# A change to a kernel

A Trainium2 kernel in Tile for eight cores. Each change is traced through the code before it is run; then its result is given, and at the end why.

## The inputs

From the reference program:

~~~python
D_MODEL = 1024
BATCH = 1
SEQ = 1024
DEPTH = 1
N_MIXERS = 2
EXPAND = 2
D_INNER = EXPAND * D_MODEL
SSD_HEAD_DIM = 64
SSD_HEADS = D_INNER // SSD_HEAD_DIM
SSD_GROUPS = 8
SSD_STATE = 128
SSD_CONV = 5
SSD_CHUNK = 128
CONV_DIM = D_INNER + 2 * SSD_GROUPS * SSD_STATE
SSD_IN = D_INNER + CONV_DIM + 2 * SSD_HEADS
POOL_WINDOWS = (2, 4, 8, 16)
POOL_GROUPS = len(POOL_WINDOWS)
POOL_GROUP_DIM = D_INNER // POOL_GROUPS
POOL_IN = 2 * D_INNER
EPS = 1e-6
DT_MIN = 1e-3
DT_MAX = 1e-1
kernel_name = "bidir_ssd_pool_hybrid"
_drawn_inputs = setup_float32
def setup_float32(seed: int = 0) -> dict:
    key = jax.random.key(0)
    ks = jax.random.split(key, 20)
    n_ssd = len(range(0, DEPTH, N_MIXERS))
    n_pool = DEPTH - n_ssd
    f32 = jnp.float32
    x = jax.random.normal(ks[0], (BATCH, SEQ, D_MODEL), f32)
    norm_w = 1.0 + 0.02 * jax.random.normal(ks[1], (DEPTH, D_MODEL), f32)
    ssd_w_in = jax.random.normal(ks[2], (n_ssd, D_MODEL, SSD_IN), f32) * D_MODEL ** -0.5
    ssd_conv_w = jax.random.normal(ks[3], (n_ssd, SSD_CONV, CONV_DIM), f32) * SSD_CONV ** -0.5
    ssd_conv_b = 0.02 * jax.random.normal(ks[4], (n_ssd, CONV_DIM), f32)
    dt0 = jnp.exp(jax.random.uniform(ks[5], (n_ssd, 2, SSD_HEADS), f32,
                                     math.log(DT_MIN), math.log(DT_MAX)))
    ssd_dt_bias = dt0 + jnp.log(-jnp.expm1(-dt0))
    ssd_a_log = jnp.log(jax.random.uniform(ks[6], (n_ssd, 2, SSD_HEADS), f32, 1.0, 16.0))
    ssd_d = 1.0 + 0.1 * jax.random.normal(ks[7], (n_ssd, SSD_HEADS), f32)
    ssd_norm_w = 1.0 + 0.02 * jax.random.normal(ks[8], (n_ssd, D_INNER), f32)
    ssd_w_out = jax.random.normal(ks[9], (n_ssd, D_INNER, D_MODEL), f32) * D_INNER ** -0.5
    pool_w_in = jax.random.normal(ks[10], (n_pool, D_MODEL, POOL_IN), f32) * D_MODEL ** -0.5
    pool_mix_w = jax.random.normal(ks[11], (n_pool, POOL_GROUPS, POOL_GROUP_DIM, POOL_GROUP_DIM),
                                   f32) * POOL_GROUP_DIM ** -0.5
    pool_scale = 1.0 + 0.1 * jax.random.normal(ks[12], (n_pool, D_INNER), f32)
    pool_w_out = jax.random.normal(ks[13], (n_pool, D_INNER, D_MODEL), f32) * D_INNER ** -0.5
    final_norm_w = 1.0 + 0.02 * jax.random.normal(ks[14], (D_MODEL,), f32)
    return {"x": x, "norm_w": norm_w,
            "ssd_w_in": ssd_w_in, "ssd_conv_w": ssd_conv_w, "ssd_conv_b": ssd_conv_b,
            "ssd_dt_bias": ssd_dt_bias, "ssd_a_log": ssd_a_log, "ssd_d": ssd_d,
            "ssd_norm_w": ssd_norm_w, "ssd_w_out": ssd_w_out,
            "pool_w_in": pool_w_in, "pool_mix_w": pool_mix_w, "pool_scale": pool_scale,
            "pool_w_out": pool_w_out, "final_norm_w": final_norm_w}
def setup_float32(seed=0):
    import zlib
    import numpy as np
    out = dict(_drawn_inputs(seed))
    spreads = {}
    factors = {}
    for name, (base, spread) in spreads.items():
        noise = np.random.default_rng([zlib.crc32(name.encode()), seed]).standard_normal(out[name].shape)
        drawn = base * np.exp(spread * noise) if base else spread * noise
        out[name] = __import__('jax').numpy.asarray(drawn.astype(out[name].dtype))
    for name, factor in factors.items():
        out[name] = (out[name] * factor).astype(out[name].dtype)
    return out
def setup_inputs():
    return {k: jnp.asarray(v).astype(jnp.bfloat16) for k, v in setup_float32(0).items()}
~~~

## The kernel

This version passes the check below.

~~~python
from concourse import mybir
import concourse.bass as bass
ALL = ("core_a", "core_b", "hbm")
BF = mybir.dt.bfloat16
F32 = mybir.dt.float32
AF = mybir.ActivationFunctionType
OP = mybir.AluOpType
EPS = 1e-6
GROUPS = [list(range(8))]
def input_shard_spec():
    return {
        "ssd_w_out": (None, None, ALL),
        "ssd_d": (None, ALL),
        "ssd_dt_bias": (None, None, ALL),
        "ssd_a_log": (None, None, ALL),
    }
def kernel(tc, ins, outs):
    nc = tc.nc
    V, G, S, T, SP = nc.vector, nc.gpsimd, nc.scalar, nc.tensor, nc.sync
    x, win, wout = ins["x"], ins["ssd_w_in"], ins["ssd_w_out"]
    convw, convb = ins["ssd_conv_w"], ins["ssd_conv_b"]
    out = outs[0]
    LNEXP = "natural_log_exp_and_others"
    order = [3, 4, 2, 5, 1, 6, 0, 7]
    forder = [0, 7, 1, 6, 2, 5, 3, 4]
    ck = lambda c: slice(128 * c, 128 * c + 128)
    with (
        tc.sbuf_pool(name="const", bufs=1) as cp,
        tc.sbuf_pool(name="big", bufs=1) as bp,
        tc.sbuf_pool(name="work", bufs=3) as wp,
        tc.sbuf_pool(name="rep", bufs=3) as rp,
        tc.sbuf_pool(name="row", bufs=2) as qp,
        tc.psum_pool(name="psA", bufs=5) as pA,
        tc.psum_pool(name="psC", bufs=3) as pC,
        tc.manual_schedule(),
    ):
        ident = cp.tile([128, 128], BF, name="ident")
        masks = cp.tile([128, 2, 128], BF, name="masks")
        smask = cp.tile([128, 2, 128], BF, name="smask")
        ones = cp.tile([128, 128], BF, name="ones")
        epst = cp.tile([128, 1], F32, name="epst")
        nrm = cp.tile([8, 128], BF, name="nrm")
        snrm = cp.tile([16, 128], BF, name="snrm")
        prm = cp.tile([6, 4, 128], BF, name="prm")
        dtb = cp.tile([128, 8], BF, name="dtb")
        alog = cp.tile([128, 8], BF, name="alog")
        drow = cp.tile([128, 4], BF, name="drow")
        xT = bp.tile([128, 8, 1024], BF, name="xT", tag="xT")
        xTn = bp.tile([128, 8, 1024], BF, name="xTn", tag="xTn")
        Wbc = bp.tile([128, 8, 2, 128], BF, name="Wbc", tag="Wbc")
        Wx = bp.tile([128, 8, 256], BF, name="Wx", tag="Wx")
        Wz = bp.tile([128, 8, 256], BF, name="Wz", tag="Wz")
        Wdt64 = bp.tile([128, 8, 2, 32], BF, name="Wdt64")
        Wdt = bp.tile([128, 8, 2, 4], BF, name="Wdt")
        xres = bp.tile([128, 8, 128], BF, name="xres")
        wo = bp.tile([128, 16, 128], BF, name="wo")
        fnw = bp.tile([128, 1024], BF, name="fnw")
        def xload(eng, k):
            eng.dma_start(out=xT[:, k, :], in_=x[0, :, ck(k)], transpose=True)
        V.memset(ones[:], 1.0)
        V.memset(epst[:], EPS)
        def tri(dst, op, pat, mult):
            G.affine_select(out=dst, in_=ones[:], pattern=[[pat, 128]], compare_op=op, fill=0.0,
                            base=0, channel_multiplier=mult)
        wv_ = win[0].rearrange("(k p) c -> p k c", p=128)
        wbc_ = win[0, :, 4096:6144].rearrange("(k p) (b c) -> p k b c", p=128, b=2)
        S.preload_act_table_set(LNEXP)
        for k in range(8):
            xload(SP, k)
        pid_g = G.partition_id()
        G.dma_start(out=nrm[0:8, :], in_=ins["norm_w"][0].rearrange("(k p) -> k p", p=128))
        def wbcload(k0, k1):
            for j in range(2):
                G.dma_start(out=Wbc[:, k0:k1, j], in_=wbc_[:, k0:k1, j, bass.ds(pid_g * 128, 128)])
        wbcload(0, 2)
        tri(ident[:], OP.is_equal, -1, 1)
        wbcload(2, 8)
        G.dma_start(out=Wdt64[:], in_=wv_[:, :, 6144:6208].rearrange("p k (d j) -> p k d j", d=2))
        for q, (o, pt, mu) in enumerate(((OP.is_ge, 1, -1), (OP.is_ge, -1, 1))):
            tri(masks[:, q, :], o, pt, mu)
        for q, (o, pt, mu) in enumerate(((OP.is_gt, -1, 1), (OP.is_gt, 1, -1))):
            tri(smask[:, q, :], o, pt, mu)
        pid_s = SP.partition_id()
        SP.dma_start(out=dtb[:], in_=ins["ssd_dt_bias"][0].flatten().unsqueeze(0).to_broadcast([128, 8]))
        SP.dma_start(out=alog[:], in_=ins["ssd_a_log"][0].flatten().unsqueeze(0).to_broadcast([128, 8]))
        SP.dma_start(out=prm[0:5, 0:2, :], in_=convw[0, :, 2048:4096].rearrange("k (b c) -> k b c", b=2)[:, :, bass.ds(pid_s * 128, 128)])
        SP.dma_start(out=prm[0:5, 2:4, :], in_=convw[0, :, bass.ds(pid_s * 256, 256)].rearrange("k (t p) -> k t p", p=128))
        SP.dma_start(out=prm[5:6, 0:2, :], in_=convb[:, 2048:4096].rearrange("k (b c) -> k b c", b=2)[:, :, bass.ds(pid_s * 128, 128)])
        SP.dma_start(out=prm[5:6, 2:4, :], in_=convb[:, bass.ds(pid_s * 256, 256)].rearrange("k (t p) -> k t p", p=128))
        SP.dma_start(out=drow[:], in_=ins["ssd_d"][:].to_broadcast([128, 4]))
        SP.dma_start(out=snrm[:], in_=ins["ssd_norm_w"][0].rearrange("(k p) -> k p", p=128))
        pre = [bp.tile([128, 1028], BF, name=f"pre{t}") for t in range(4)]
        for t in range(4):
            G.memset(pre[t][:, 0:2], 0.0)
            G.memset(pre[t][:, 1026:1028], 0.0)
        nps = pC.tile([128, 8], BF, name="nps", tag="C")
        T.transpose(nps[:], nrm[:], ident[0:8, 0:8])
        ncol = cp.tile([128, 8], F32, name="ncol")
        V.tensor_copy(ncol[:], nps[:])
        G.tensor_copy(Wdt[:], Wdt64[:, :, :, bass.ds(pid_g * 4, 4)])
        G.dma_start(out=Wx[:], in_=wv_[:, :, bass.ds(pid_g * 256 + 2048, 256)])
        G.dma_start(out=Wz[:], in_=wv_[:, :, bass.ds(pid_g * 256, 256)])
        accBC = [pA.tile([128, 512], F32, name=f"accBC{i}", tag="A") for i in range(4)]
        dtps = pC.tile([128, 8, 8], F32, name="dtps", tag="C")
        ssp = pC.tile([128, 8], F32, name="ssp", tag="C")
        pcol = cp.tile([128, 4, 6], F32, name="pcol")
        pcolb = cp.tile([128, 4, 6], BF, name="pcolb")
        dgw = bp.tile([128, 4, 5, 128], BF, name="dgw", tag="dgw")
        aneg = cp.tile([128, 8], F32, name="aneg")
        sqs = {}
        def dtmm(k):
            for c in range(8):
                T.matmul(dtps[:, c, :], xTn[:, k, ck(c)], Wdt[:, k].rearrange("p a b -> p (a b)"),
                         start=(k == 0 and c == 0), stop=(k == 7), skip_group_check=True)
        def ssmm(k):
            for c in range(8):
                T.matmul(ssp[:, c:c + 1], sqs[k][:, ck(c)], ones[:, 0:1],
                         start=(k == 0 and c == 0), stop=(k == 7), skip_group_check=True)
        for k in range(8):
            sqs[k] = qp.tile([128, 1024], BF, name="sq", tag="sq", bufs=3)
            S.activation(sqs[k][:], xT[:, k, :], AF.Square)
            V.tensor_scalar(xTn[:, k, :], xT[:, k, :], ncol[:, k:k + 1], None, OP.mult)
            for t in range(2):
                for h in range(2):
                    T.matmul(accBC[2 * t + h][:], Wbc[:, k, t, :], xTn[:, k, 512 * h:512 * h + 512],
                             start=(k == 0), stop=(k == 7))
            if k >= 1:
                ssmm(k - 1)
            if k >= 4:
                dtmm(k - 4)
        ssmm(7)
        for k in range(4, 8):
            dtmm(k)
        rl = cp.tile([128, 8], F32, name="rl")
        rlb = cp.tile([128, 8], BF, name="rlb")
        S.activation(rl[:], ssp[:], AF.Ln, scale=1.0 / 1024, bias=epst[:])
        S.activation(rl[:], rl[:], AF.Exp, scale=-0.5)
        V.tensor_copy(rlb[:], rl[:])
        def evac_pre(t, h, ps):
            V.tensor_tensor(pre[t][:, 2 + 512 * h:2 + 512 * h + 512], ps[:], rbc[:, 512 * h:512 * h + 512], OP.mult)
        def xproj(t, h):
            a = pA.tile([128, 512], F32, name="accx", tag="A")
            for k in range(8):
                T.matmul(a[:], Wx[:, k, 128 * t:128 * t + 128], xTn[:, k, 512 * h:512 * h + 512],
                         start=(k == 0), stop=(k == 7))
            return a
        v = cp.tile([128, 8, 8], F32, name="v")
        av = cp.tile([128, 8, 8], F32, name="av")
        dt = cp.tile([128, 8, 8], F32, name="dt")
        dA = cp.tile([128, 8, 8], F32, name="dA")
        ahi = cp.tile([128, 8, 8], BF, name="ahi")
        alo = cp.tile([128, 8, 8], BF, name="alo")
        V.tensor_tensor(v[:], dtps[:], rl[:].unsqueeze(2).to_broadcast([128, 8, 8]), OP.mult)
        V.tensor_tensor(v[:], v[:], dtb[:].unsqueeze(1).to_broadcast([128, 8, 8]), OP.add)
        V.scalar_tensor_tensor(av[:], v[:], -1.0, v[:], OP.mult, OP.max)
        S.activation(av[:], av[:], AF.Exp, scale=-1.0)
        S.activation(av[:], av[:], AF.Ln, bias=1.0)
        S.activation(aneg[:], alog[:], AF.Exp)
        V.tensor_scalar(aneg[:], aneg[:], -1.0, None, OP.mult)
        pps = pC.tile([128, 4, 6], BF, name="pps", tag="C")
        for t in range(4):
            T.transpose(pps[:, t, :], prm[:, t, :], ident[0:6, 0:6])
        ax = {0: xproj(0, 0)}
        rbc = bp.tile([128, 1024], F32, name="rbc")
        for h in range(2):
            rps = pC.tile([128, 4, 128], F32, name="rps", tag="C")
            for j in range(4):
                T.matmul(rps[:, j, :], rlb[:, 4 * h + j:4 * h + j + 1].to_broadcast([128, 128]), ident[:], start=True, stop=True)
            S.copy(rbc[:, 512 * h:512 * h + 512], rps[:].rearrange("p a b -> p (a b)"))
        V.scalar_tensor_tensor(dt[:], v[:], 0.0, av[:], OP.max, OP.add)
        V.tensor_tensor(dA[:], dt[:], aneg[:].unsqueeze(1).to_broadcast([128, 8, 8]), OP.mult)
        V.tensor_copy(ahi[:], dA[:])
        V.tensor_tensor(alo[:], dA[:], ahi[:], OP.subtract)
        V.tensor_copy(pcol[:], pps[:])
        V.tensor_copy(pcolb[:], pps[:])
        scol = cp.tile([128, 16], F32, name="scol")
        res = {}
        Ps = {}
        def re_build(c, eng):
            r = rp.tile([128, 2, 4, 128], BF, name="RE", tag="RE" if eng is G else "REv")
            eng.tensor_tensor(r[:], masks[:].unsqueeze(2).to_broadcast([128, 2, 4, 128]),
                              ahi[:, c, :].rearrange("p (d h) -> p d h", d=2).unsqueeze(3).to_broadcast([128, 2, 4, 128]),
                              OP.mult)
            res[c] = r
        def decay(c):
            r = res[c]
            ep = pC.tile([128, 512], F32, name="ep", tag="C")
            T.matmul(ep[:], smask[:, 0, :], r[:, 0].rearrange("p h l -> p (h l)"), start=True, stop=False)
            T.matmul(ep[:], smask[:, 1, :], r[:, 1].rearrange("p h l -> p (h l)"), start=False, stop=True)
            P = bp.tile([128, 4, 128], BF, name=f"P{c}")
            S.activation(P[:].rearrange("p h l -> p (h l)"), ep[:], AF.Exp)
            Ps[c] = P
        smp = pC.tile([128, 192], F32, name="smp", tag="C")
        sme = cp.tile([128, 192], F32, name="sme")
        wv = cp.tile([128, 8, 4, 4], F32, name="wv")
        decx = bp.tile([128, 6, 8, 64], BF, name="decx")
        xs = {}
        def decays():
            for q, (lt, j0) in enumerate(((masks[:, 0, :], 0), (masks[:, 1, :], 4), (smask[:, 0, :], 0), (smask[:, 1, :], 4))):
                o = smp[:, 32 * q:32 * q + 32].rearrange("p (c h) -> p c h", h=4)
                T.matmul(o, lt, ahi[:, :, j0:j0 + 4], start=True, stop=False)
                T.matmul(o, lt, alo[:, :, j0:j0 + 4], start=False, stop=True)
            dco = smp[:, 128:192].rearrange("p (i j) -> p i j", j=8)
            T.matmul(dco[:, :, 0:4], ones[:], ahi[:, :, 0:4], start=True, stop=False)
            T.matmul(dco[:, :, 0:4], ones[:], alo[:, :, 0:4], start=False, stop=True)
            for i in range(8):
                T.matmul(dco[:, i, 4:8], ones[:], ahi[:, 7 - i, 4:8], start=True, stop=False)
                T.matmul(dco[:, i, 4:8], ones[:], alo[:, 7 - i, 4:8], start=False, stop=True)
            S.activation(sme[:], smp[:], AF.Exp)
        def xs_expand(c):
            w_ = bp.tile([128, 4, 4, 64], BF, name=f"xs{c}")
            G.tensor_copy(w_[:], wv[:, c].unsqueeze(3).to_broadcast([128, 4, 4, 64]))
            xs[c] = w_
        def dec_expand(i):
            G.tensor_copy(decx[:, i - 1], sme[:, 128 + 8 * i:136 + 8 * i].unsqueeze(2).to_broadcast([128, 8, 64]))
        def dgwb(t):
            G.tensor_tensor(dgw[:, t], ident[:].unsqueeze(1).to_broadcast([128, 5, 128]),
                            pcolb[:, t, 0:5].unsqueeze(2).to_broadcast([128, 5, 128]), OP.mult)
        re_build(order[0], G)
        re_build(order[1], V)
        dgwb(0)
        dgwb(1)
        for t in range(2):
            for h in range(2):
                evac_pre(t, h, accBC[2 * t + h])
        re_build(order[2], G)
        ax[1] = xproj(0, 1)
        decays()
        G.tensor_copy(wv[:, :, 0:2, :], dt[:].rearrange("p c (d h) -> p c d h", d=2))
        G.tensor_tensor(wv[:, :, 2:4, :], dt[:].rearrange("p c (d h) -> p c d h", d=2),
                        sme[:, 64:128].rearrange("p (d c h) -> p c d h", d=2, h=4), OP.mult)
        dgwb(2)
        dgwb(3)
        re_build(order[4], G)
        evac_pre(2, 0, ax[0])
        re_build(order[3], V)
        evac_pre(2, 1, ax[1])
        ax[2] = xproj(1, 0)
        decay(order[0])
        decay(order[1])
        ax[3] = xproj(1, 1)
        decay(order[2])
        re_build(order[6], G)
        re_build(order[5], V)
        evac_pre(3, 0, ax[2])
        decay(order[3])
        re_build(order[7], V)
        evac_pre(3, 1, ax[3])
        for i in range(1, 7):
            xs_expand(forder[i - 1])
            dec_expand(i)
        xs_expand(forder[6])
        xs_expand(forder[7])
        act = bp.tile([128, 4, 1024], BF, name="act")
        cpss = {}
        def conv(t, h):
            cps = pA.tile([128, 512], F32, name="cps", tag="A")
            for k in range(5):
                T.matmul(cps[:], dgw[:, t, k, :], pre[t][:, 512 * h + k:512 * h + k + 512],
                         start=(k == 0), stop=(k == 4))
            cpss[t, h] = cps
        def silu(t, h):
            S.activation(act[:, t, 512 * h:512 * h + 512], cpss[t, h][:], AF.Silu, bias=pcol[:, t, 5:6])
        conv(0, 0)
        decay(order[4])
        conv(0, 1)
        decay(order[5])
        conv(1, 0)
        decay(order[6])
        conv(1, 1)
        decay(order[7])
        for t in range(2):
            for h in range(2):
                silu(t, h)
        BT, CT = act[:, 0, :], act[:, 1, :]
        conv(2, 0)
        conv(3, 0)
        Bn = bp.tile([128, 8, 128], BF, name="Bn", tag="Wbc")
        cbs = bp.tile([128, 8, 128], BF, name="cbs")
        cbm = bp.tile([128, 8, 2, 128], BF, name="cbm", tag="dgw2")
        for h in range(2):
            cb = pC.tile([128, 4, 128], F32, name="cb", tag="C")
            for j in range(4):
                T.matmul(cb[:, j, :], BT[:, ck(4 * h + j)], CT[:, ck(4 * h + j)], start=True, stop=True)
            S.copy(cbs[:, 4 * h:4 * h + 4, :], cb[:])
            V.tensor_tensor(cbm[:, 4 * h:4 * h + 4], cbs[:, 4 * h:4 * h + 4, :].unsqueeze(2).to_broadcast([128, 4, 2, 128]),
                            masks[:].unsqueeze(1).to_broadcast([128, 4, 2, 128]), OP.mult)
        silu(2, 0)
        silu(3, 0)
        for h in range(2):
            bps = pC.tile([128, 4, 128], BF, name="bps", tag="C")
            for j in range(4):
                T.transpose(bps[:, j, :], BT[:, ck(4 * h + j)], ident[:])
            S.copy(Bn[:, 4 * h:4 * h + 4, :], bps[:])
        conv(2, 1)
        conv(3, 1)
        silu(2, 1)
        silu(3, 1)
        Drow = drow[:].unsqueeze(2).to_broadcast([128, 4, 64])
        Pm = {}
        def mix(c):
            m = bp.tile([128, 2, 4, 128], BF, name=f"M{c}")
            V.tensor_tensor(m[:], Ps[c][:].unsqueeze(1).to_broadcast([128, 2, 4, 128]),
                            cbm[:, c].unsqueeze(2).to_broadcast([128, 2, 4, 128]), OP.mult)
            Pm[c] = m
        for n in range(4):
            mix(order[n])
        zt = bp.tile([128, 8, 256], BF, name="zt", tag="Wx")
        zps = {}
        def zproj(n):
            zp = pA.tile([128, 2, 256], F32, name="zp", tag="A")
            for j, c in enumerate(order[2 * n:2 * n + 2]):
                for k in range(8):
                    T.matmul(zp[:, j, :], xTn[:, k, ck(c)], Wz[:, k, :], start=(k == 0), stop=(k == 7))
            zps[n] = zp
        def zsilu(n):
            for j, c in enumerate(order[2 * n:2 * n + 2]):
                S.activation(zt[:, c, :], zps[n][:, j, :], AF.Silu, scale=rl[:, c:c + 1])
        xd = bp.tile([128, 8, 4, 64], BF, name="xd")
        def xscale(c):
            xps = pC.tile([128, 2, 128], BF, name="xps", tag="C")
            for t in range(2):
                T.transpose(xps[:, t, :], act[:, 2 + t, ck(c)], ident[:])
            xn = wp.tile([128, 256], BF, name="xn", tag="xn")
            S.copy(xn[:], xps[:].rearrange("p a b -> p (a b)"))
            V.tensor_tensor(
                xs[c][:], xn[:].rearrange("p (h q) -> p h q", h=4).unsqueeze(1).to_broadcast([128, 4, 4, 64]),
                xs[c][:], OP.mult)
            G.tensor_tensor(xd[:, c], xn[:].rearrange("p (h q) -> p h q", h=4), Drow, OP.mult)
        Hs = bp.tile([128, 8, 512], BF, name="Hs")
        def state(i):
            sp = pA.tile([128, 512], F32, name="sp", tag="A")
            T.matmul(sp[:, 0:256], Bn[:, i, :], xs[i][:, 2].rearrange("p h q -> p (h q)"), start=True, stop=True)
            T.matmul(sp[:, 256:512], Bn[:, 7 - i, :], xs[7 - i][:, 3].rearrange("p h q -> p (h q)"), start=True, stop=True)
            if i == 0:
                S.copy(Hs[:, 1, :], sp[:])
            else:
                tmp = wp.tile([128, 512], BF, name="tmp", tag="tmp")
                V.tensor_tensor(tmp[:], Hs[:, i, :], decx[:, i - 1].rearrange("p a b -> p (a b)"), OP.mult)
                V.tensor_tensor(Hs[:, i + 1, :], tmp[:], sp[:], OP.add)
        sps = pC.tile([128, 16], BF, name="sps", tag="C")
        T.transpose(sps[:], snrm[:], ident[0:16, 0:16])
        V.tensor_copy(scol[:], sps[:])
        for n in range(4):
            xscale(forder[2 * n])
            xscale(forder[2 * n + 1])
            zproj(n)
            if n > 0:
                state(n - 1)
            zsilu(n)
        state(3)
        S.preload_act_table_set(LNEXP)
        G.dma_start(out=xres[:], in_=x[0, :, bass.ds(pid_g * 128, 128)].rearrange("(c p) e -> p c e", p=128))
        G.dma_start(out=wo[:], in_=wout[0].rearrange("(k p) e -> p k e", p=128))
        G.dma_start(out=fnw[:], in_=ins["final_norm_w"][:].unsqueeze(0).to_broadcast([128, 1024]))
        G.tensor_tensor(wo[:], wo[:], scol[:].unsqueeze(2).to_broadcast([128, 16, 128]), OP.mult)
        yT = bp.tile([128, 8, 2, 128], BF, name="yT", tag="Wz")
        yA = bp.tile([128, 2, 8, 512], BF, name="yA", tag="xT")
        yB = bp.tile([128, 2, 8, 512], BF, name="yB", tag="xTn")
        hs = bp.tile([128, 8, 128], BF, name="hs")
        hall = [bp.tile([128, 2, 8, 128], BF, name=f"hall{q}") for q in range(4)]
        pieces = [(0, 2), (2, 2), (4, 2), (6, 1), (7, 1)]
        ybuf = [yA[:, 0], yA[:, 1], yB[:, 0], yB[:, 1, :, 0:256], yB[:, 1, :, 256:512]]
        hbuf = [hall[0][:], hall[1][:], hall[2][:], hall[3][:, 0:1], hall[3][:, 1:2]]
        st = {}
        def stA(n):
            c = order[n]
            yo = pA.tile([128, 2, 4, 64], F32, name="yo", tag="A")
            lo, hi = (0 if c > 0 else 1), (2 if c < 7 else 1)
            if c > 0:
                T.matmul(yo[:, 0].rearrange("p h q -> p (h q)"), CT[:, ck(c)], Hs[:, c, 0:256], start=True, stop=True)
            if c < 7:
                T.matmul(yo[:, 1].rearrange("p h q -> p (h q)"), CT[:, ck(c)], Hs[:, 7 - c, 256:512], start=True, stop=True)
            tt = wp.tile([128, 2, 4, 64], BF, name="tt", tag="tt")
            ev = sme[:, 0:64].rearrange("p (d c h) -> p c d h", d=2, h=4)[:, c]
            V.tensor_tensor(tt[:, lo:hi], yo[:, lo:hi], ev[:, lo:hi].unsqueeze(3).to_broadcast([128, hi - lo, 4, 64]), OP.mult)
            yp = pA.tile([128, 256], F32, name="yp", tag="A")
            T.matmul(yp[:], ident[:], xd[:, c].rearrange("p h q -> p (h q)"), start=True, stop=False, skip_group_check=True)
            for d in range(2):
                for h in range(4):
                    T.matmul(yp[:, 64 * h:64 * h + 64], Pm[c][:, d, h, :], xs[c][:, d, h, :],
                             start=False, stop=False, skip_group_check=True)
            st[n] = (tt, yp, lo, hi)
        def stB(n):
            c = order[n]
            tt, yp, lo, hi = st[n]
            for d in range(lo, hi):
                T.matmul(yp[:], ident[:], tt[:, d].rearrange("p h q -> p (h q)"),
                         start=False, stop=(d == hi - 1), skip_group_check=True)
            yg = wp.tile([128, 256], BF, name="yg", tag="yg")
            V.tensor_tensor(yg[:], yp[:], zt[:, c, :], OP.mult)
            ysq = wp.tile([128, 256], BF, name="ysq", tag="ysq")
            ss = wp.tile([128, 1], F32, name="ss", tag="ss")
            S.activation(ysq[:], yg[:], AF.Square, accum_out=ss[:])
            S.activation(ss[:], ss[:], AF.Ln, scale=1.0 / 256, bias=epst[:])
            S.activation(ss[:], ss[:], AF.Exp, scale=-0.5)
            dg = wp.tile([128, 128], BF, name="dg", tag="dg")
            S.activation(dg[:], ident[:], AF.Copy, scale=ss[:])
            st[n] = (yg, dg)
        def stC(n):
            yg, dg = st[n]
            ytp = pC.tile([128, 2, 128], F32, name="ytp", tag="C")
            for t in range(2):
                T.matmul(ytp[:, t, :], yg[:, 128 * t:128 * t + 128], dg[:], start=True, stop=True)
            S.copy(yT[:, n], ytp[:])
        def outp(q):
            n0, m = pieces[q]
            for j in range(m):
                c = order[n0 + j]
                op_ = pC.tile([128, 128], F32, name="op_", tag="C")
                for r in range(8):
                    for t in range(2):
                        T.matmul(op_[:], ybuf[q][:, r, 256 * j + 128 * t:256 * j + 128 * t + 128], wo[:, 2 * r + t, :],
                                 start=(r == 0 and t == 0), stop=(r == 7 and t == 1))
                V.tensor_tensor(hs[:, n0 + j, :], op_[:], xres[:, c, :], OP.add)
        def fin(q):
            n0, m = pieces[q]
            for j in range(m):
                c = order[n0 + j]
                hrow = hbuf[q][:, j].rearrange("p r e -> p (r e)")
                hsq = qp.tile([128, 1024], BF, name="hsq", tag="hsq")
                fs = wp.tile([128, 1], F32, name="fs", tag="fs")
                S.activation(hsq[:], hrow, AF.Square, accum_out=fs[:])
                S.activation(fs[:], fs[:], AF.Ln, scale=1.0 / 1024, bias=epst[:])
                S.activation(fs[:], fs[:], AF.Exp, scale=-0.5)
                ob = qp.tile([128, 1024], BF, name="ob", tag="ob")
                V.tensor_tensor(ob[:], hrow, fnw[:], OP.mult)
                V.tensor_scalar(ob[:], ob[:], fs[:], None, OP.mult)
                SP.dma_start(out=out[0, ck(c), :], in_=ob[:])
        with tc.collective(replica_groups=GROUPS, shared_outs=[yA[:], yB[:]] + [t[:] for t in hall], sems=10) as cc:
            def gather(k, dst, src, pat):
                inc = cc.remote_dma_broadcast_einops(dst, src, remote_sem=cc.sems[k], repeat=pat)
                cc.wait_inc(cc.sems[k], inc, acquire=[dst])
            def gy(q):
                n0, m = pieces[q]
                gather(q, ybuf[q], yT[:, n0:n0 + m].rearrange("p m t l -> p (m t l)"), "R p f -> S p R f")
            def gh(q):
                n0, m = pieces[q]
                gather(5 + q, hbuf[q], hs[:, n0:n0 + m, :], "R p j e -> S p j R e")
            for m in range(10):
                if m < 8:
                    stA(m)
                if 1 <= m < 9:
                    stB(m - 1)
                if m >= 2:
                    stC(m - 2)
                if m in (1, 3, 5):
                    state(4 + m // 2)
                if m in (0, 1, 2, 3):
                    mix(order[4 + m])
                if m in (3, 5, 7):
                    gy((m - 3) // 2)
                if m == 8:
                    gy(3)
                    outp(0)
                    gh(0)
                if m == 9:
                    gy(4)
            outp(1)
            gh(1)
            outp(2)
            gh(2)
            fin(0)
            outp(3)
            gh(3)
            fin(1)
            outp(4)
            gh(4)
            fin(2)
            fin(3)
            fin(4)
~~~

## The check

Each version is built for the chip and then run in the instruction-level simulator with its race detector on. The run must end, and the outputs must be finite and agree with the reference within bounds. A version can fail by a data race, a semaphore race, a deadlock, NaN or inf, wrong values, a read of memory that it has not written, or a refusal by the build. The simulator fills memory that was never written with NaN and refuses most reads of bytes that still belong to an earlier tile. Tile gives a tile its slot at its first write; tiles of one tag take their slots in the order in which the code first writes them, while other ready work may be reordered; a deadlock over slots is found when the kernel is built.

## Change 1, to the kernel above

~~~diff
--- before.py
+++ after.py
@@ -9,7 +9,9 @@
 GROUPS = [list(range(8))]
 def input_shard_spec():
     return {
-        "ssd_w_out": (None, None, ALL),
+        "ssd_w_out": (None, ALL, None),
+        "ssd_norm_w": (None, ALL),
+        "final_norm_w": (ALL,),
         "ssd_d": (None, ALL),
         "ssd_dt_bias": (None, None, ALL),
         "ssd_a_log": (None, None, ALL),
@@ -40,7 +42,7 @@
         ones = cp.tile([128, 128], BF, name="ones")
         epst = cp.tile([128, 1], F32, name="epst")
         nrm = cp.tile([8, 128], BF, name="nrm")
-        snrm = cp.tile([16, 128], BF, name="snrm")
+        snrm = cp.tile([2, 128], BF, name="snrm")
         prm = cp.tile([6, 4, 128], BF, name="prm")
         dtb = cp.tile([128, 8], BF, name="dtb")
         alog = cp.tile([128, 8], BF, name="alog")
@@ -53,8 +55,8 @@
         Wdt64 = bp.tile([128, 8, 2, 32], BF, name="Wdt64")
         Wdt = bp.tile([128, 8, 2, 4], BF, name="Wdt")
         xres = bp.tile([128, 8, 128], BF, name="xres")
-        wo = bp.tile([128, 16, 128], BF, name="wo")
-        fnw = bp.tile([128, 1024], BF, name="fnw")
+        wo = bp.tile([128, 2, 1024], BF, name="wo")
+        fnw = bp.tile([128, 128], BF, name="fnw")
         def xload(eng, k):
             eng.dma_start(out=xT[:, k, :], in_=x[0, :, ck(k)], transpose=True)
         V.memset(ones[:], 1.0)
@@ -74,7 +76,8 @@
                 G.dma_start(out=Wbc[:, k0:k1, j], in_=wbc_[:, k0:k1, j, bass.ds(pid_g * 128, 128)])
         wbcload(0, 2)
         tri(ident[:], OP.is_equal, -1, 1)
-        wbcload(2, 8)
+        for k in range(2, 8, 2):
+            wbcload(k, k + 2)
         G.dma_start(out=Wdt64[:], in_=wv_[:, :, 6144:6208].rearrange("p k (d j) -> p k d j", d=2))
         for q, (o, pt, mu) in enumerate(((OP.is_ge, 1, -1), (OP.is_ge, -1, 1))):
             tri(masks[:, q, :], o, pt, mu)
@@ -89,6 +92,9 @@
         SP.dma_start(out=prm[5:6, 2:4, :], in_=convb[:, bass.ds(pid_s * 256, 256)].rearrange("k (t p) -> k t p", p=128))
         SP.dma_start(out=drow[:], in_=ins["ssd_d"][:].to_broadcast([128, 4]))
         SP.dma_start(out=snrm[:], in_=ins["ssd_norm_w"][0].rearrange("(k p) -> k p", p=128))
+        SP.dma_start(out=fnw[:], in_=ins["final_norm_w"][:].unsqueeze(0).to_broadcast([128, 128]))
+        SP.dma_start(out=wo[:], in_=wout[0].rearrange("(k p) e -> p k e", p=128))
+        SP.dma_start(out=xres[:], in_=x[0, :, bass.ds(pid_s * 128, 128)].rearrange("(c p) e -> p c e", p=128))
         pre = [bp.tile([128, 1028], BF, name=f"pre{t}") for t in range(4)]
         for t in range(4):
             G.memset(pre[t][:, 0:2], 0.0)
@@ -144,6 +150,12 @@
                 T.matmul(a[:], Wx[:, k, 128 * t:128 * t + 128], xTn[:, k, 512 * h:512 * h + 512],
                          start=(k == 0), stop=(k == 7))
             return a
+        rbc = bp.tile([128, 1024], F32, name="rbc")
+        for h in range(2):
+            rps = pC.tile([128, 4, 128], F32, name="rps", tag="C")
+            for j in range(4):
+                T.matmul(rps[:, j, :], rlb[:, 4 * h + j:4 * h + j + 1].to_broadcast([128, 128]), ident[:], start=True, stop=True)
+            (S.copy if h == 0 else V.tensor_copy)(rbc[:, 512 * h:512 * h + 512], rps[:].rearrange("p a b -> p (a b)"))
         v = cp.tile([128, 8, 8], F32, name="v")
         av = cp.tile([128, 8, 8], F32, name="av")
         dt = cp.tile([128, 8, 8], F32, name="dt")
@@ -161,19 +173,13 @@
         for t in range(4):
             T.transpose(pps[:, t, :], prm[:, t, :], ident[0:6, 0:6])
         ax = {0: xproj(0, 0)}
-        rbc = bp.tile([128, 1024], F32, name="rbc")
-        for h in range(2):
-            rps = pC.tile([128, 4, 128], F32, name="rps", tag="C")
-            for j in range(4):
-                T.matmul(rps[:, j, :], rlb[:, 4 * h + j:4 * h + j + 1].to_broadcast([128, 128]), ident[:], start=True, stop=True)
-            S.copy(rbc[:, 512 * h:512 * h + 512], rps[:].rearrange("p a b -> p (a b)"))
         V.scalar_tensor_tensor(dt[:], v[:], 0.0, av[:], OP.max, OP.add)
         V.tensor_tensor(dA[:], dt[:], aneg[:].unsqueeze(1).to_broadcast([128, 8, 8]), OP.mult)
         V.tensor_copy(ahi[:], dA[:])
         V.tensor_tensor(alo[:], dA[:], ahi[:], OP.subtract)
         V.tensor_copy(pcol[:], pps[:])
         V.tensor_copy(pcolb[:], pps[:])
-        scol = cp.tile([128, 16], F32, name="scol")
+        scol = cp.tile([128, 2], F32, name="scol")
         res = {}
         Ps = {}
         def re_build(c, eng):
@@ -216,41 +222,41 @@
         def dgwb(t):
             G.tensor_tensor(dgw[:, t], ident[:].unsqueeze(1).to_broadcast([128, 5, 128]),
                             pcolb[:, t, 0:5].unsqueeze(2).to_broadcast([128, 5, 128]), OP.mult)
-        re_build(order[0], G)
-        re_build(order[1], V)
-        dgwb(0)
-        dgwb(1)
         for t in range(2):
             for h in range(2):
                 evac_pre(t, h, accBC[2 * t + h])
-        re_build(order[2], G)
+        re_build(order[0], G)
+        dgwb(0)
+        re_build(order[1], V)
         ax[1] = xproj(0, 1)
         decays()
+        evac_pre(2, 0, ax[0])
+        re_build(order[3], V)
+        dgwb(1)
+        re_build(order[2], G)
         G.tensor_copy(wv[:, :, 0:2, :], dt[:].rearrange("p c (d h) -> p c d h", d=2))
         G.tensor_tensor(wv[:, :, 2:4, :], dt[:].rearrange("p c (d h) -> p c d h", d=2),
                         sme[:, 64:128].rearrange("p (d c h) -> p c d h", d=2, h=4), OP.mult)
         dgwb(2)
-        dgwb(3)
-        re_build(order[4], G)
-        evac_pre(2, 0, ax[0])
-        re_build(order[3], V)
         evac_pre(2, 1, ax[1])
         ax[2] = xproj(1, 0)
         decay(order[0])
         decay(order[1])
-        ax[3] = xproj(1, 1)
-        decay(order[2])
-        re_build(order[6], G)
         re_build(order[5], V)
         evac_pre(3, 0, ax[2])
+        ax[3] = xproj(1, 1)
+        re_build(order[4], G)
+        dgwb(3)
+        re_build(order[6], V)
         decay(order[3])
+        decay(order[2])
+        evac_pre(3, 1, ax[3])
         re_build(order[7], V)
-        evac_pre(3, 1, ax[3])
+        xs_expand(forder[0])
+        xs_expand(forder[1])
         for i in range(1, 7):
-            xs_expand(forder[i - 1])
             dec_expand(i)
-        xs_expand(forder[6])
-        xs_expand(forder[7])
+            xs_expand(forder[i + 1])
         act = bp.tile([128, 4, 1024], BF, name="act")
         cpss = {}
         def conv(t, h):
@@ -262,13 +268,13 @@
         def silu(t, h):
             S.activation(act[:, t, 512 * h:512 * h + 512], cpss[t, h][:], AF.Silu, bias=pcol[:, t, 5:6])
         conv(0, 0)
+        decay(order[5])
+        conv(0, 1)
         decay(order[4])
-        conv(0, 1)
-        decay(order[5])
         conv(1, 0)
         decay(order[6])
+        decay(order[7])
         conv(1, 1)
-        decay(order[7])
         for t in range(2):
             for h in range(2):
                 silu(t, h)
@@ -303,7 +309,7 @@
             V.tensor_tensor(m[:], Ps[c][:].unsqueeze(1).to_broadcast([128, 2, 4, 128]),
                             cbm[:, c].unsqueeze(2).to_broadcast([128, 2, 4, 128]), OP.mult)
             Pm[c] = m
-        for n in range(4):
+        for n in range(8):
             mix(order[n])
         zt = bp.tile([128, 8, 256], BF, name="zt", tag="Wx")
         zps = {}
@@ -338,8 +344,8 @@
                 tmp = wp.tile([128, 512], BF, name="tmp", tag="tmp")
                 V.tensor_tensor(tmp[:], Hs[:, i, :], decx[:, i - 1].rearrange("p a b -> p (a b)"), OP.mult)
                 V.tensor_tensor(Hs[:, i + 1, :], tmp[:], sp[:], OP.add)
-        sps = pC.tile([128, 16], BF, name="sps", tag="C")
-        T.transpose(sps[:], snrm[:], ident[0:16, 0:16])
+        sps = pC.tile([128, 2], BF, name="sps", tag="C")
+        T.transpose(sps[:], snrm[:], ident[0:2, 0:2])
         V.tensor_copy(scol[:], sps[:])
         for n in range(4):
             xscale(forder[2 * n])
@@ -349,19 +355,15 @@
                 state(n - 1)
             zsilu(n)
         state(3)
+        for t in range(2):
+            V.tensor_scalar(wo[:, t, :], wo[:, t, :], scol[:, t:t + 1], None, OP.mult)
         S.preload_act_table_set(LNEXP)
-        G.dma_start(out=xres[:], in_=x[0, :, bass.ds(pid_g * 128, 128)].rearrange("(c p) e -> p c e", p=128))
-        G.dma_start(out=wo[:], in_=wout[0].rearrange("(k p) e -> p k e", p=128))
-        G.dma_start(out=fnw[:], in_=ins["final_norm_w"][:].unsqueeze(0).to_broadcast([128, 1024]))
-        G.tensor_tensor(wo[:], wo[:], scol[:].unsqueeze(2).to_broadcast([128, 16, 128]), OP.mult)
         yT = bp.tile([128, 8, 2, 128], BF, name="yT", tag="Wz")
-        yA = bp.tile([128, 2, 8, 512], BF, name="yA", tag="xT")
-        yB = bp.tile([128, 2, 8, 512], BF, name="yB", tag="xTn")
-        hs = bp.tile([128, 8, 128], BF, name="hs")
-        hall = [bp.tile([128, 2, 8, 128], BF, name=f"hall{q}") for q in range(4)]
+        part = bp.tile([128, 8, 8, 128], BF, name="part", tag="xTn")
+        recv = bp.tile([128, 8, 8, 128], BF, name="recv", tag="xT")
+        hs = bp.tile([128, 8, 130], BF, name="hs")
+        hall = bp.tile([128, 8, 8, 130], BF, name="hall")
         pieces = [(0, 2), (2, 2), (4, 2), (6, 1), (7, 1)]
-        ybuf = [yA[:, 0], yA[:, 1], yB[:, 0], yB[:, 1, :, 0:256], yB[:, 1, :, 256:512]]
-        hbuf = [hall[0][:], hall[1][:], hall[2][:], hall[3][:, 0:1], hall[3][:, 1:2]]
         st = {}
         def stA(n):
             c = order[n]
@@ -394,77 +396,86 @@
             S.activation(ysq[:], yg[:], AF.Square, accum_out=ss[:])
             S.activation(ss[:], ss[:], AF.Ln, scale=1.0 / 256, bias=epst[:])
             S.activation(ss[:], ss[:], AF.Exp, scale=-0.5)
-            dg = wp.tile([128, 128], BF, name="dg", tag="dg")
-            S.activation(dg[:], ident[:], AF.Copy, scale=ss[:])
-            st[n] = (yg, dg)
+            st[n] = (yg, ss)
         def stC(n):
-            yg, dg = st[n]
-            ytp = pC.tile([128, 2, 128], F32, name="ytp", tag="C")
+            yg, ss = st[n]
+            ytp = pC.tile([128, 2, 128], BF, name="ytp", tag="C")
             for t in range(2):
-                T.matmul(ytp[:, t, :], yg[:, 128 * t:128 * t + 128], dg[:], start=True, stop=True)
+                T.transpose(ytp[:, t, :], yg[:, 128 * t:128 * t + 128], ident[:])
             S.copy(yT[:, n], ytp[:])
-        def outp(q):
+        def stD(n):
+            yg, ss = st[n]
+            for e in range(2):
+                pp = pA.tile([128, 4, 128], F32, name="pp", tag="A")
+                for t in range(2):
+                    T.matmul(pp[:].rearrange("p r e -> p (r e)"), yT[:, n, t, :], wo[:, t, 512 * e:512 * e + 512], start=(t == 0), stop=(t == 1))
+                if e == 0:
+                    S.activation(part[:, n, 4 * e:4 * e + 4, :], pp[:], AF.Copy, scale=ss[:])
+                else:
+                    V.tensor_scalar(part[:, n, 4 * e:4 * e + 4, :], pp[:], ss[:], None, OP.mult)
+        def hsum(q):
             n0, m = pieces[q]
-            for j in range(m):
-                c = order[n0 + j]
-                op_ = pC.tile([128, 128], F32, name="op_", tag="C")
+            for j in range(n0, n0 + m):
+                c = order[j]
+                hp = pC.tile([128, 128], F32, name="hp", tag="C")
+                T.matmul(hp[:], ident[:], xres[:, c, :], start=True, stop=False)
                 for r in range(8):
-                    for t in range(2):
-                        T.matmul(op_[:], ybuf[q][:, r, 256 * j + 128 * t:256 * j + 128 * t + 128], wo[:, 2 * r + t, :],
-                                 start=(r == 0 and t == 0), stop=(r == 7 and t == 1))
-                V.tensor_tensor(hs[:, n0 + j, :], op_[:], xres[:, c, :], OP.add)
+                    T.matmul(hp[:], ident[:], recv[:, j, r, :], start=False, stop=(r == 7))
+                V.tensor_tensor(hs[:, j, 0:128], hp[:], fnw[:], OP.mult)
+                hsq = wp.tile([128, 128], BF, name="hsq", tag="hsq")
+                S.activation(hsq[:], hp[:], AF.Square, accum_out=hs[:, j, 128:130].bitcast(F32))
         def fin(q):
             n0, m = pieces[q]
-            for j in range(m):
-                c = order[n0 + j]
-                hrow = hbuf[q][:, j].rearrange("p r e -> p (r e)")
-                hsq = qp.tile([128, 1024], BF, name="hsq", tag="hsq")
+            for j in range(n0, n0 + m):
+                c = order[j]
                 fs = wp.tile([128, 1], F32, name="fs", tag="fs")
-                S.activation(hsq[:], hrow, AF.Square, accum_out=fs[:])
+                V.reduce_sum(fs[:], hall[:, j, :, 128:130].bitcast(F32).rearrange("p r o -> p (r o)"), axis=mybir.AxisListType.X)
                 S.activation(fs[:], fs[:], AF.Ln, scale=1.0 / 1024, bias=epst[:])
                 S.activation(fs[:], fs[:], AF.Exp, scale=-0.5)
-                ob = qp.tile([128, 1024], BF, name="ob", tag="ob")
-                V.tensor_tensor(ob[:], hrow, fnw[:], OP.mult)
-                V.tensor_scalar(ob[:], ob[:], fs[:], None, OP.mult)
-                SP.dma_start(out=out[0, ck(c), :], in_=ob[:])
-        with tc.collective(replica_groups=GROUPS, shared_outs=[yA[:], yB[:]] + [t[:] for t in hall], sems=10) as cc:
-            def gather(k, dst, src, pat):
-                inc = cc.remote_dma_broadcast_einops(dst, src, remote_sem=cc.sems[k], repeat=pat)
-                cc.wait_inc(cc.sems[k], inc, acquire=[dst])
-            def gy(q):
+                ob = bp.tile([128, 8, 128], BF, name=f"ob{c}", tag=f"xs{c}")
+                V.tensor_scalar(ob[:], hall[:, j, :, 0:128], fs[:], None, OP.mult)
+                SP.dma_start(out=out[0, ck(c), :], in_=ob[:].rearrange("p r e -> p (r e)"))
+        with tc.collective(replica_groups=GROUPS, shared_outs=[recv[:], hall[:]], sems=10) as cc:
+            def gp(q):
                 n0, m = pieces[q]
-                gather(q, ybuf[q], yT[:, n0:n0 + m].rearrange("p m t l -> p (m t l)"), "R p f -> S p R f")
+                dst = recv[:, n0:n0 + m]
+                inc = cc.remote_dma_broadcast_einops(dst, part[:, n0:n0 + m], remote_sem=cc.sems[q],
+                                                     rearrange="R p j S e -> S p j R e")
+                cc.wait_inc(cc.sems[q], inc, acquire=[dst])
             def gh(q):
                 n0, m = pieces[q]
-                gather(5 + q, hbuf[q], hs[:, n0:n0 + m, :], "R p j e -> S p j R e")
-            for m in range(10):
+                dst = hall[:, n0:n0 + m]
+                inc = cc.remote_dma_broadcast_einops(dst, hs[:, n0:n0 + m, :], remote_sem=cc.sems[5 + q],
+                                                     repeat="R p j e -> S p j R e")
+                cc.wait_inc(cc.sems[5 + q], inc, acquire=[dst])
+            for m in range(11):
                 if m < 8:
                     stA(m)
                 if 1 <= m < 9:
                     stB(m - 1)
-                if m >= 2:
-                    stC(m - 2)
                 if m in (1, 3, 5):
                     state(4 + m // 2)
-                if m in (0, 1, 2, 3):
-                    mix(order[4 + m])
-                if m in (3, 5, 7):
-                    gy((m - 3) // 2)
-                if m == 8:
-                    gy(3)
-                    outp(0)
+                if 2 <= m < 10:
+                    stC(m - 2)
+                if m >= 3:
+                    stD(m - 3)
+                if m in (4, 6, 8):
+                    gp((m - 4) // 2)
+                if m == 9:
+                    gp(3)
+                    hsum(0)
                     gh(0)
-                if m == 9:
-                    gy(4)
-            outp(1)
+                if m == 10:
+                    gp(4)
+            hsum(1)
             gh(1)
-            outp(2)
+            hsum(2)
             gh(2)
             fin(0)
-            outp(3)
+            hsum(3)
             gh(3)
             fin(1)
-            outp(4)
+            hsum(4)
             gh(4)
             fin(2)
             fin(3)
~~~

### Trace

1. Hunks, in order:
   - Shard spec: `ssd_w_out` by rows, `ssd_norm_w` and `final_norm_w` sharded.
   - Tiles: `snrm` [2,128], `wo` [128,2,1024], `fnw` [128,128].
   - `wbcload(2, 8)` split into three pairs.
   - `fnw`, `wo` and `xres` loads moved to SP.
   - `rbc`/`rps` moved ahead of `v`, second half evacuated by V (tag "C").
   - `scol` [128,2]. Order of `re_build`, `dgwb`, `evac_pre`, `decay`, `xs_expand` changed (tags RE, REv, A, C).
   - All eight `mix` calls up front.
   - `sps` [128,2]; `wo` scaled on V.
   - `part` (tag xTn), `recv` (tag xT), `hs`/`hall` with 130 columns.
   - `stB` keeps `ss`; `stC` transposes; `stD` and `hsum` are new, the body of `fin` changed; semaphores 0-9; loop to m=10.

2. Shapes of the new shards. `ssd_w_out` has 2048 rows, so 256 per core: `"(k p) e -> p k e"` gives [128,2,1024], equal to `wo`. `ssd_norm_w` gives 256 values, k=2, equal to `snrm`. `final_norm_w` gives 128 values. Core r holds inner channels 256r to 256r+255 (`pid_g * 256 + 2048`), the rows its shard carries, and output columns 128r (`pid_s * 128`), the columns of its `fnw`. Values line up.

3. `wbcload` for k=2,4,6 writes [2:4], [4:6], [6:8], so all of 2..7. The moved loads write untagged tiles before any reader. `wo` is then scaled in place by `scol[:, t:t+1]`, written earlier on V; all `stD` reads follow.

4. The `rps` move. First writes of tag "C" run nps, dtps, ssp, rps, rps, pps, with three slots. Could the second `rps` need the slot of `dtps`, whose reader `V.tensor_tensor(v[:], dtps[:], ...)` now stands behind `V.tensor_copy(rbc...)` on V? A strict rotation would produce that cycle. However, slots are taken from a pool of free ones at the first write. By then `nps` has had its last reader (`ncol`) and `ssp` its last reader (the Ln into `rl`), while `dtps` is still live. The two `rps` tiles fit in the two other slots, and `dtps` keeps its own. `pps` comes after the `v` read. No cycle arises with a free pool.

5. `rbc` readers: `evac_pre` follows both halves, one from S and one from V. `rlb` is written before the PE broadcast matmuls. Closed by order in the code and tracked dependencies.

6. Tag A, early part. Four `accBC` and `accx` for `ax[0]` fill five slots. The four `evac_pre` calls precede `xproj(0, 1)`, so slots are free. `ax[0]` is evacuated before `ax[2]`, and `ax[1]` before it too. `evac_pre(3, 0, ax[2])` precedes `ax[3]`, and `evac_pre(3, 1, ax[3])` precedes `conv(0, 0)`. Four convs before the silus fit.

7. Tag REv, three buffers: V builds order[1], [3], [5], [6], [7]. The fourth, [6], takes the slot of [1], and `decay(order[1])` is written earlier. The fifth needs the slot of [3], and `decay(order[3])` stands before `re_build(order[7], V)`. PE reaches `decay(order[3])` after `ax[3]`, which needs no later V work. Tag RE has [0], [2], [4]: three tiles, three slots. Every chunk gets one build and one decay.

8. GpSimd chain: re[0], `dgwb(0)`, `dgwb(1)`, re[2], then `wv` from `sme`. `sme` comes from `decays()`, which needs `masks`, `smask`, `ones`, `ahi` and `alo`. `decay(order[2])` waits on re[2], ahead of `wv`. No loop. `xs_expand` covers forder[0], [1], then i+1 = 2..7; `dec_expand` covers 1..6.

9. `mix(order[4..7])` earlier: `Ps` of all eight chunks and `cbm` are complete in the code above it. Each M tile has its own name. Closes.

10. Loop pipeline. At m=3: stA(3), stB(2), state(5), stC(1), stD(0). At m=10: stD(7), then gp(4). `ss` has three buffers: stB(3) at m=4 reuses that of n=0, last read by stD(0) at m=3. `yg` of n=0 was last read by stC(0) at m=2. `tt` of n is consumed one trip later. States 4, 5, 6 run at m=1, 3, 5, giving Hs[5], [6], [7] before stA(2), (4), (6), which need them.

11. Tag A in that loop. After yp3 come sp, pp, pp, yo4, yp4; yp3 is still live until stB(3), after yp4. With five slots, does yp4 find a free one? sp and both pp have had their readers, so only yp3 and yo4 are held. Again the free pool decides; three slots stand available. At any trip at most yo, two yp and a transient are live.

12. `stD` values. `yT[:, n, t, :]` is channels by tokens, so `pp` has tokens on partitions, and the per-partition `ss` applies the group norm after the projection. `scol` is folded into `wo`. N is 512 fp32, one 2 KiB bank. The `ytp` transposes are bf16 in and out; the Trainium skill's page on PSUM says a two-byte transpose writes in pairs, right for even, aligned, unit-step rows, and 128 columns satisfy that.

13. Aliases. `part` replaces xTn, last read by `zproj(3)`, before stD(0). `recv` replaces xT, last read in the first k loop; its remote writers are covered by `shared_outs=[recv[:], hall[:]]`. `ob` uses tag `xs{c}`: 2048 bytes against 2048, and the last `xs[c]` reads are in `state` and `stA`, before `fin`.

14. Exchange. `"R p j S e -> S p j R e"` maps src [128,m,8,128] to dst of equal shape: `part[:, j, S]` from rank R lands in `recv[:, j, R]` on S. gp(0) at m=4 follows stD(1); gp(1) at m=6 follows stD(3); gp(2) at m=8 follows stD(5); gp(3) at m=9 follows stD(6); gp(4) at m=10 follows stD(7). Semaphores 0-4 and 5-9 are each used once. The printed lines do not show the helper's `rearrange` branch.

15. `hsum`: `hp` sums `xres[:, c, :]` and eight `recv` blocks, start once and stop at r=7. V and S both read `hp`. The Trainium skill's PSUM page counts even read against read in one bank as a collision, but Tile serializes two engines on the same bank of one tensor. `accum_out=hs[:, j, 128:130].bitcast(F32)` begins at byte 260j+256, a multiple of 4, one fp32 per partition.

16. Could the raw fp32 halves in a bf16 tile read as NaN? The only reads are the remote copy of `hs`, same dtype, and the fp32 view in `fin`; arithmetic uses columns 0:128. `hall` rows step 130 bf16, 65 fp32, so the view is well formed and `reduce_sum` adds eight fp32 values into `fs`. The norm then divides by 1024, with `fnw` already applied after the squares' source.

17. Weighing. Space shrinks: the 4 KiB `hsq` and `ob` buffers in `qp` and the `dg` buffers go, while `hall` grows by 256 bytes. The riskiest new access is the second `rps` write while `dtps` is live, closed by `ssp` and `nps` being free. Remaining uncertainty lies in the all-to-all form and the bitcast view. The forecast is a pass.

Verdict before the run: it passes the check (chance of passing: 78 in 100).

### Result

The version produced NaN or inf.

~~~text
concourse.bass_interp.WorkerFailure: Worker process crashed during simulation: 3 (exit code 1), 4 (exit code 1)
Worker 3 raised bass_rust.NonfiniteError: hs_862 has 2 nan elements, 0.006009615384615385%
(The other workers' errors are in this exception's `raised`, and on stderr.)
~~~

## Trying a fix

Workers 3 and 4 crashed; worker 3's line counts 2 NaN elements in `hs_862`, 0.0060096 percent, hence 33280 elements: 128 x 2 x 130, the bf16 source of a two-chunk `gh`. The change put an fp32 sum into columns 128:130 through `accum_out=hs[:, j, 128:130].bitcast(F32)`. Its low half holds arbitrary mantissa bits, and 254 of 65536 patterns are bf16 NaNs: about one among a piece's 256 sums. Step 16 named this risk but dismissed the same-dtype copy as harmless. As long as `gh` reads them as bf16, the transported columns must be finite bf16 numbers while retaining the sum's accuracy. A rounded high part and a bf16 remainder, like `ahi` and `alo`, supply both within 130 columns; `fin` must add them. Its bitcast is the only other such view.

~~~diff
--- before.py
+++ after.py
@@ -424,5 +424,8 @@
                 V.tensor_tensor(hs[:, j, 0:128], hp[:], fnw[:], OP.mult)
                 hsq = wp.tile([128, 128], BF, name="hsq", tag="hsq")
-                S.activation(hsq[:], hp[:], AF.Square, accum_out=hs[:, j, 128:130].bitcast(F32))
+                hq = wp.tile([128, 1], F32, name="hq", tag="hq")
+                S.activation(hsq[:], hp[:], AF.Square, accum_out=hq[:])
+                V.tensor_copy(hs[:, j, 128:129], hq[:])
+                V.tensor_tensor(hs[:, j, 129:130], hq[:], hs[:, j, 128:129], OP.subtract)
         def fin(q):
             n0, m = pieces[q]
@@ -430,5 +433,7 @@
                 c = order[j]
                 fs = wp.tile([128, 1], F32, name="fs", tag="fs")
-                V.reduce_sum(fs[:], hall[:, j, :, 128:130].bitcast(F32).rearrange("p r o -> p (r o)"), axis=mybir.AxisListType.X)
+                fr = wp.tile([128, 8, 1], F32, name="fr", tag="fr")
+                V.tensor_tensor(fr[:], hall[:, j, :, 128:129], hall[:, j, :, 129:130], OP.add)
+                V.reduce_sum(fs[:], fr[:].rearrange("p r o -> p (r o)"), axis=mybir.AxisListType.X)
                 S.activation(fs[:], fs[:], AF.Ln, scale=1.0 / 1024, bias=epst[:])
                 S.activation(fs[:], fs[:], AF.Exp, scale=-0.5)
~~~

Both extra columns now hold finite bf16 values, each written before `gh` sends them, and `fin` restores the sum in fp32 to about 16 bits before reducing over eight ranks. The two new tags need 12 and 96 bytes per partition before padding, well inside the room that the removed `ob` and `hsq` buffers left. V now waits for S once per chunk, with no later work behind that wait. A fault in the still unrun `fin` path is the remaining risk. Chance of passing: 87 in 100.

The patched version passed the check.

The run confirms that the check passes once both extra columns hold genuine bf16 values; it was not run on a chip. That cures the fault, keeps the 130 columns and the rest of the change, and gives up the exact fp32 sum. "with no later work behind that wait" is false: V's remainder, and all V work written after it, stand behind S's Square. No cycle follows. The printed lines show no other place to mend.

## Why change 1 failed

The rule comes from the stated check and from the message, which names `hs` at the size of the send's source: a NaN can fail a version where an operand holds one in the dtype of the view through which it is read, a copy's source included. Before the change `hs` carried only bf16 results, and the sum of squares stayed in the fp32 tile `fs` on each core.

On a chip only the checker objects: the Trainium skill's DMA page calls the default op a memcpy, and `fin` reassembles the fp32.

The trace in hindsight. Step 16 went wrong. It asked the deciding question and closed it with "The only reads are the remote copy of `hs`, same dtype, and the fp32 view in `fin`; arithmetic uses columns 0:128". That assumed a copy is not judged as a read of numbers. The bf16 view through which the copy reads `hs` is what exposes the halves.

Counting would have shown it: the eight chunks give 1024 sums per core, so about four NaN halves are expected on each core, and a clean run over eight cores was most unlikely. Step 17 then listed "the bitcast view" as remaining uncertainty but ranked the `rps` slot as the riskiest access.

The slot counts in steps 6, 7 and 11 and the pairing of `gp` with `stD` in step 14 recount correctly. Step 4 has its order wrong, though its conclusion holds: `ssmm(0)` runs at k=1 and `dtmm(0)` only at k=4, so `ssp` is first written before `dtps`. Even a strict rotation would give the two `rps` tiles the slots of `nps` and `ssp`, without the cycle that the step names.

To carry over. Where a change packs fp32 bits into a bf16 tile, list every operand that reads those columns as bf16, copies and broadcasts included, and estimate how often the low half forms a NaN or inf pattern under a check that rejects them.
